# State-space block, GLU, FFN, attention and mixture of experts

A Trainium2 kernel in Tile, and a series of changes to it. Each change is traced through the code, then its result is given.

The kernel runs a 256-token, 1024-wide trunk: an S5 layer, a gated linear unit, an FFN, eight head-pair steps of attention and an eight-expert mixture. Weights pass through the object `ws`, which loads the entries of one list in order into raw buffers with DMAs on `nc.sync`, splits the entries flagged `True` into a high and a low part, and hands them out strictly in list order by `get` or `take`. TensorE accumulates products in PSUM, ScalarE and VectorE evacuate them, and GpSimd applies the layer-norm gain and bias to `x1`. Each expert is worked in `NJ` = 7 chunks of six weight pieces, and where `pas` is zero expert 0 runs under a runtime test on `n0`, with a 64-slot form in `If` and the full 96-slot form in `Else`. Semaphores between engines are generated from the tracked reads and writes of each buffer.

## The inputs

The reference program's inputs, by name, type and shape:

~~~text
x: float32 [1, 256, 1024]
s5_w_in: float32 [1, 1024, 1024]
s5_a_re: float32 [1, 64, 64]
s5_a_im: float32 [1, 64, 64]
s5_log_dt: float32 [1, 64]
s5_b_re: float32 [1, 64, 64, 16]
s5_b_im: float32 [1, 64, 64, 16]
s5_c_re: float32 [1, 64, 16, 64]
s5_c_im: float32 [1, 64, 16, 64]
s5_d: float32 [1, 1024]
s5_w_glu: float32 [1, 1024, 2048]
attn_w_qkv: float32 [1, 1024, 9216]
attn_w_o: float32 [1, 1024, 1024]
rel_bias: float32 [32, 16]
ffn_w1: float32 [1, 1024, 2816]
ffn_w3: float32 [1, 1024, 2816]
ffn_w2: float32 [1, 2816, 1024]
moe_w_router: float32 [1, 1024, 8]
moe_w1: float32 [1, 8, 1024, 3584]
moe_w3: float32 [1, 8, 1024, 3584]
moe_w2: float32 [1, 8, 3584, 1024]
ln_g: float32 [2, 2, 1024]
ln_b: float32 [2, 2, 1024]
~~~

## The kernel

This version passes the check below. Parts that the changes do not touch are left out, as marked.

~~~python
import math
from contextlib import ExitStack
import numpy as np
import concourse.bass as bass
import concourse.tile as tile
from concourse import mybir
from concourse._compat import with_exitstack
F32 = mybir.dt.float32
F32R = mybir.dt.float32r
I32 = mybir.dt.int32
U32 = mybir.dt.uint32
ACTF = mybir.ActivationFunctionType
ALU = mybir.AluOpType
AX = mybir.AxisListType
PSUM = bass.MemoryType.PSUM
DRAM = bass.MemoryType.DRAM
D, S, G, P, C, H = 1024, 256, 64, 64, 16, 16
FF, FE, E = 2816, 3584, 8
NFP = FF // 256
NJ = FE // 512
ALPHA = 4.0 ** 0.25
EPS = 1e-5
NEG = -1e30
MAGIC = 12582912.0
NVEC = 9
GM = (7, 8)
PIECES = 6 * NJ
RANKS = (7, 4, 0, 5, 1, 2, 3, 6)
CAPS = tuple(96 if i == 0 or r < 4 else 64 for i, r in enumerate(RANKS))
GROUPS = ((0,), (1, 2, 3, 4), (5, 6, 7))
SLOTS = max(sum(CAPS[i] for i in g) for g in GROUPS)
def gorder(hp):
    return (1, 2, 0) if hp else (0, 1, 2)
class Stream:
    def __init__(self, nc, seq, raw, pairs):
        self.nc, self.seq = nc, seq
        self.free, self.pairs = list(raw), list(pairs)
# ... lines 38 to 41 left out
    def cuts(self, i, tail):
        if i == 0:
            return [lambda q, c=c: q[:, 1024 * c:1024 * c + 1024] for c in range(2)]
        if i < len(self.seq) - tail:
            return [lambda q: q]
        return [lambda q, c=c: q.rearrange("p (f c) -> p f c", c=1024)[:, :, 512 * c:512 * c + 512] for c in range(2)]
    def load(self):
        while self.free and self.nload < len(self.seq):
            ap, n, _ = self.seq[self.nload]
            if callable(ap):
                ap = ap()
                if ap is None:
                    return
            t = self.free.pop(0)
            for cut in self.cuts(self.nload, 1):
                self.nc.sync.dma_start(out=cut(t[:, 0:n]), in_=cut(ap))
            self.loaded[self.nload] = t
            self.nload += 1
    def add(self, raw=(), pairs=()):
        self.free.extend(raw)
        self.pairs.extend(pairs)
        self.load()
    def state(self):
        return {k: v.copy() if isinstance(v, (list, dict)) else v for k, v in vars(self).items()}
    def set(self, state):
        for k, v in state.items():
            setattr(self, k, v.copy() if isinstance(v, (list, dict)) else v)
    def same(self, state):
        def ids(s):
            return ([id(p) for p in s["free"]], *(sorted((k, id(p)) for k, p in s[n].items()) for n in ("loaded", "ready")),
                    s["nload"], s["cur"])
        return ids(vars(self)) == ids(state)
    def split(self, upto, eng=None):
        while self.nsplit in self.loaded and self.nsplit <= upto:
            i = self.nsplit
            _, n, s = self.seq[i]
            if s:
                if not self.pairs:
                    return
                t = self.loaded.pop(i)
                pair = self.pairs.pop(0)
                hi, lo = pair
                for cut in self.cuts(i, 6):
                    t_, h_, l_ = (cut(q[:, 0:n]) for q in (t, hi, lo))
                    self.nc.scalar.copy(out=h_, in_=t_)
                    (eng or self.nc.vector).tensor_tensor(out=l_, in0=t_, in1=h_, op=ALU.subtract)
                self.ready[i] = pair
                self.back(t)
            else:
                self.ready[i] = self.loaded.pop(i)
            self.nsplit += 1
            self.load()
    def retire(self, buf):
        self.gone.append(buf)
        self.free, self.pairs = ([p for p in q if p is not buf] for q in (self.free, self.pairs))
    def back(self, buf):
        if not any(buf is g for g in self.gone):
            (self.pairs if isinstance(buf, tuple) else self.free).append(buf)
    def release(self):
        for p in self.last:
            self.back(p)
        self.last = []
        self.load()
    def take(self):
        self.split(self.cur)
        self.cur += 1
        return self.ready.pop(self.cur - 1)
    def get(self, ahead=9, hold=False, eng=None):
        if not hold:
            self.release()
        self.split(self.cur + ahead, eng)
        p = self.ready.pop(self.cur)
        self.last.append(p)
        self.cur += 1
        return p
@with_exitstack
def trunk(ctx: ExitStack, tc: tile.TileContext, a, out, dbg=None):
    nc = tc.nc
    ctx.enter_context(tc.manual_schedule())
    V, A, T, Q = nc.vector, nc.scalar, nc.tensor, nc.gpsimd
    def dump(name, ap):
        if dbg and name in dbg:
            nc.gpsimd.dma_start(out=dbg[name], in_=ap)
    def pool(name, bufs=1, **k):
        return tc.tile_pool(name=name, bufs=bufs, reuse_waits="tile", **k)
# ... lines 127 to 129 left out
    dram = ctx.enter_context(tc.tile_pool(name="dram", bufs=1, space=DRAM))
    raw = [ring.tile([128, 2048], F32, name=f"raw{i}") for i in range(4)]
    pairs = []
    seq = []
    for i in range(4):
        seq.append((a["w_in"][i], 2048, False))
    for i in range(8):
        seq.append((a["w_glu"][i], 2048, True))
    for i in range(3 * NFP):
        seq.append((a["ffn"][i], 2048, True))
    for hp in range(8):
        qk = [(a["qk"][3 * hp + g], 2048, True) for g in gorder(hp)]
        v = [(a["wv"][2 * hp + i], 1536, True) for i in range(2)]
        seq += v + qk if hp == 0 else qk + v
    for i in range(4):
        seq.append((a["w_o"][i], 2048, True))
    def gain_bias(i):
        return bass.AP(a["ln"].tensor, i * 2 * D, [[0, 128], [1, 2 * D]])
    first = []
    def piece(i, j):
        if i == 0:
            return a["moe"][j]
        return lambda: a["moe"][first[i] + j] if first else None
    moe_seq = []
    for n in range(E * NJ + 1):
        for m, qs in ((n, range(4)), (n - 1, (4, 5)))[::-1 if n == NJ else 1]:
            if 0 <= m < E * NJ:
                moe_seq += [(piece(m // NJ, 6 * (m % NJ) + q), 2048, False) for q in qs]
    idn = const.tile([128, 160], F32, name="idn")
    ident, ident4 = idn[:, 0:128], idn[:, 128:160]
    uni = const.tile([128, 256], F32, name="uni")
    lnT = const.tile([128, 4, 2, 8], F32, name="lnT")
    ones, iota = uni[:, 0:128], uni[:, 128:256]
    xT = [act.tile([128, 8, S], F32R, name=f"xT{i}") for i in range(2)]
# ... lines 164 to 168 left out
    prm = sp.tile([128, 104], F32, name="prm")
    bb = sq.tile([128, 2, 32, C], F32, name="b_in")
    cc = sq.tile([128, 2, 32, C], F32, name="c_in")
    x0T = sq.tile([128, 8, S], F32, name="x0T")
# ... lines 173 to 177 left out
    A.dma_start(out=cc, in_=a["s5c"])
    ws = Stream(nc, seq + moe_seq, raw, pairs)
    A.dma_start(out=uni, in_=a["uni"][:, 0:256])
    A.dma_start(out=lnT, in_=a["lnT"])
    cnt = [0]
    def tmp(shape=(128, 32), dt=F32):
        cnt[0] += 1
        return sq.tile(list(shape), dt, name=f"t{cnt[0]}")
# ... lines 186 to 192 left out
    def stt(in0, s, in1, op0, op1, o=None):
        o = tmp() if o is None else o
        V.scalar_tensor_tensor(out=o, in0=in0, scalar=s, in1=in1, op0=op0, op1=op1)
        return o
    def tt(in0, in1, op, o=None):
        o = tmp() if o is None else o
        V.tensor_tensor(out=o, in0=in0, in1=in1, op=op)
        return o
    M_, A_, S_ = ALU.mult, ALU.add, ALU.subtract
# ... lines 202 to 298 left out
    def together(*gens):
        gens = list(gens)
        while gens:
            gens = [g for g in gens if next(g, g) is not g]
    tab = sp.tile([128, 2, 32, 64], F32, name="tab")
    tabc, tabs = tab[:, 0], tab[:, 1]
    bpad = sp.tile([128, 2, 32, 2, 32], F32, name="bpad")
    cpad = sp.tile([128, 4, 32, 32], F32, name="cpad")
    bd = [sp.tile([128, 2, 2, 256], F32, name=f"bd{i}") for i in range(2)]
    rtab = [sp.tile([128, 4, 64], F32, name=f"rtab{i}") for i in range(2)]
    dd = sp.tile([128, 8, 128], F32, name="dd")
    d0 = sp.tile([128, 8, 128], F32, name="d0")
    dq = sq.tile([128, 8, 32], F32, name="dq")
# ... lines 312 to 328 left out
    wab = [sq.tile([128, 2, 32, 32], F32, name=f"wab{i}") for i in range(2)]
# ... lines 330 to 340 left out
    def squares():
        yield from square(ct, st, 1, (tabc[:, :, 1], tabs[:, :, 1]))
        for n in (1, 2, 4, 8, 16, 32):
            yield from square(*done[n], 2 * n)
    def double(n):
        w = [q.rearrange("p a j c -> p (a j c)")[:, 0:64 * n].rearrange("p (a j c) -> p a j c", a=2, c=n) for q in wab]
        for o, e in zip(w, done[n]):
            tt(tab[:, :, :, 0:n], e[:, None, :, None].to_broadcast([128, 2, 32, n]), M_, o=o)
        tt(w[0][:, 0], w[1][:, 1], S_, o=tabc[:, :, n:2 * n])
        tt(w[1][:, 0], w[0][:, 1], A_, o=tabs[:, :, n:2 * n])
    fac = {k: [sq.tile([128, 2, 32], F32, name=f"fac{k}{i}") for i in range(2)] for k in "qfa"}
# ... lines 352 to 376 left out
    r2t, cr_c, cr_s = (sp.tile([128, 32], F32, name=f"keep{i}") for i in range(3))
    together(squares(), small())
    uT = sp.tile([128, 8, 2, 128], F32, name="uT")
    ust = sp.tile([128, 16, 128], F32, name="ust")
# ... lines 381 to 385 left out
    def inputs(q, mms=(0, 1)):
        if 0 in mms:
            pu_[q] = ws.get(0).rearrange("p (k c) -> p k c", c=256), py.tile([128, 2, 2, 128], F32, tag="y", name="pu")
# ... lines 389 to 403 left out
    sets = [[sq.tile([128, 2, 32, C], F32, name=f"w{i}{h}") for h in range(2)] for i in range(2)]
    def products(u, x, k):
        w = sets[u]
        for i in range(2):
            tt(x[:, i][:, None].to_broadcast([128, 2, 32, C]), fac[k][i][:, :, :, None].to_broadcast([128, 2, 32, C]), M_, o=w[i])
        tt(w[0], w[1], A_, o=w[0])
    def place(u, ri, dst):
        for h in range(2):
            pp = slice(64 * h, 64 * h + 64)
            A.copy(out=dst[pp, ..., C * h:C * h + C], in_=sets[u][0][pp, ri])
# ... lines 414 to 431 left out
    def direct():
        pd = pt.tile([128, 8, 32], F32, tag="t", name="pd")
# ... lines 434 to 445 left out
    def s5_T(m):
        tp = pt.tile([128, 2, 256], F32, tag="t", name="tp")
# ... lines 448 to 455 left out
    def s5_S(m):
        b = bd[m % 2]
        s = [pS.tile([128, 2, 2, 128], F32, tag=f"s{i}", name=f"s{i}") for i in range(2)]
# ... lines 459 to 464 left out
    def s5_r(m):
        A.copy(out=rtab[m % 2][:, :, 1:64], in_=r2t[:, 4 * m:4 * m + 4, None].to_broadcast([128, 4, 63]))
    def s5_rot(m):
        s = pS_t.pop(m)
        js = slice(4 * m, 4 * m + 4)
        m1 = pm.tile([128, 4, 4, 64], F32, tag="m1", name="m1")
        m2 = pm.tile([128, 4, 4, 64], F32, tag="m2", name="m2")
# ... lines 472 to 475 left out
        g = (pw if m % 2 else pm).tile([128, 2, 2, 4, 64], F32, tag="g", name="g", bufs=1)
# ... lines 477 to 482 left out
    def s5_scan(m):
# ... lines 484 to 486 left out
        for c in range(2):
            if c == 1:
                k1 = pw.tile([128, 4, 4], F32, tag="k1", name="k1")
# ... lines 490 to 501 left out
        p = pw.tile([128, 4, 4, 2, 64], F32, tag="p", name="p", bufs=2)
# ... lines 503 to 515 left out
    def s5_out(m, p):
        y = py.tile([128, 2, 128], F32, tag="y", name="y")
# ... lines 518 to 527 left out
        gt = pw.tile([128, 256], F32, tag="gt", name="gt")
# ... lines 529 to 556 left out
    pairs.extend(tuple(ringp.tile([128, 2048], F32R, name=f"sp{i}_{h}") for h in range(2)) for i in range(2))
    ws.add(pairs=pairs)
    pw = s5.enter_context(pool("s5w", bufs=2, side="right"))
    vecs = dram.tile([H, NVEC, 128], F32, name="vecs")
    skew = dram.tile([64, H, NVEC, 64], F32, name="skew")
    oh = [pw.tile([33, 384 + H], F32, name=f"oh{i}", bufs=1) for i in range(2)]
    def bias_vectors(i):
        vs = pw.tile([H, 384], F32, tag="vs", name="vs")
        o = oh[i % 2]
        pb_ = pt.tile([H, 384], F32, tag="t", name="pb")
# ... lines 567 to 569 left out
    def passes(hl_s, hl_m):
        return ((hl_s[0], hl_m[0]), (hl_s[0], hl_m[1]), (hl_s[1], hl_m[0]))
    glu_o = {}
    def glu(n, vg, hf, pp, tag):
        if hf == 0:
            glu_o[n, vg] = [pp.tile([128, 512], F32, tag=f"{tag}{t}", name="glu") for t in range(2)]
# ... lines 576 to 607 left out
    xx = act2.tile([128, 2 * D], F32, name="xx")
# ... lines 609 to 611 left out
    bts = [ring3.tile([128, 2048], F32, name=f"raw{i}") for i in range(4, 8)]
    gbs = ExitStack()
    gb = gbs.enter_context(pool("gb", side="right")).tile([128, 2 * D], F32, name="gb")
# ... lines 615 to 618 left out
    pairs.append(tuple(ring2.tile([128, 2048], F32R, name=f"sp2_{h}") for h in range(2)))
    xps = ExitStack()
    xp = xps.enter_context(pool("ring2x"))
    pair4 = tuple(xp.tile([128, 2048], F32R, name=f"sp3_{h}") for h in range(2))
    ws.add(pairs=pairs[2:] + [pair4])
    lst = work.tile([128, 2, 2, 6], F32, name="lst", bufs=1)
    lmv = work.tile([128, 2, 2], F32, name="lmv", bufs=1)
    lr_ = work.tile([128, 2, 5], F32, name="lr_", bufs=1)
    mhalf = work.tile([128, 1], F32, name="mhalf", bufs=1)
    Q.memset(mhalf, -0.5)
    def residual(t, n, src):
        for f in residual_steps(t, n, src):
            f()
    def residual_steps(t, n, src):
        xs = x1[t][:, n * 512:n * 512 + 512]
        return [lambda: V.scalar_tensor_tensor(out=xs, in0=xs, scalar=ALPHA, in1=src, op0=M_, op1=A_),
                lambda: V.bn_stats(out=lst[:, t, n, :], in_=xs)]
    def ln_power(t):
        mv, q = lmv[:, t, :], lr_[:, t]
        V.bn_aggr(out=mv, in_=lst[:, t])
        V.tensor_scalar(out=q[:, 0:1], in0=mv[:, 1:2], scalar1=EPS, scalar2=None, op0=A_)
        Q.tensor_tensor(out=q[:, 1:2], in0=q[:, 0:1], in1=mhalf, op=ALU.pow)
    def ln_root(t):
        q = lr_[:, t]
        v, y, w_ = q[:, 0:1], q[:, 1:2], q[:, 2:3]
        V.scalar_tensor_tensor(out=w_, in0=y, scalar=v, in1=y, op0=M_, op1=M_)
        V.tensor_scalar(out=w_, in0=w_, scalar1=-0.5, scalar2=1.5, op0=M_, op1=A_)
        V.tensor_tensor(out=y, in0=y, in1=w_, op=M_)
    def ln_scale(t):
        ln_root(t)
        for n in range(2):
            xs = x1[t][:, n * 512:n * 512 + 512]
            V.tensor_scalar(out=xs, in0=xs, scalar1=lmv[:, t, 0:1], scalar2=lr_[:, t, 1:2], op0=S_, op1=M_)
    def ln_affine(t, eng, gb=gb):
        eng.tensor_tensor(out=x1[t], in0=x1[t], in1=gb[:, 0:D], op=M_)
        eng.tensor_tensor(out=x1[t], in0=x1[t], in1=gb[:, D:2 * D], op=A_)
    def flips(t, pp):
        tr = [pp.tile([128, 4, 128], F32, tag="tr", name="tr") for _ in range(2)]
        for k in range(8):
            T.transpose(tr[k // 4][:, k % 4, :], x1[t][:, k * 128:k * 128 + 128], ident)
        return tr
    def turned(i, t, tr, lnw=None, plain=None):
        cs = slice(t * 128, t * 128 + 128)
        f_ = lnw.tile([128, 8, 128], F32, tag="lnf", name="lnf") if plain is None else plain[:, :, cs]
        for j in range(5):
            if j < 4:
                g_, b_ = ([lnT[:, i, q, k:k + 1] for k in (j, 4 + j)] for q in range(2))
                A.activation(out=f_[:, j, :], in_=tr[0][:, j, :], func=ACTF.Identity, scale=g_[0], bias=b_[0])
                V.tensor_scalar(out=f_[:, 4 + j, :], in0=tr[1][:, j, :], scalar1=g_[1], scalar2=b_[1], op0=M_, op1=A_)
                yield
            if plain is None and j:
                ks = slice(j - 1, j + 4, 4)
                A.copy(out=xT[0][:, ks, cs], in_=f_[:, ks, :])
                V.tensor_tensor(out=xT[1][:, ks, cs], in0=f_[:, ks, :], in1=xT[0][:, ks, cs], op=S_)
                yield
    def weave(main, other):
        for _ in main:
            if other:
                (other.pop(0) or int)()
        for f in filter(None, other):
            f()
    def after(r):
        return [None, None, r[0], None, r[1], None, lambda: ln_power(1), lambda: ln_scale(1)]
    for vg, hf in ((0, 1), (1, 1)) if len(GM) > 1 else ((1, 0), (0, 1), (1, 1)):
        glu(0, vg, hf, pS, "s")
    gws = ExitStack()
    gw = gws.enter_context(pool("gluw", bufs=2))
    def gated(t, n, v):
        sg = gw.tile([128, 512], F32, tag="sg", name="sg")
        A.activation(out=sg, in_=glu_o[n, 1][t], func=ACTF.Sigmoid)
        return [lambda: V.tensor_tensor(out=sg, in0=sg, in1=v, op=M_)] + residual_steps(t, n, sg)
    for t in range(2):
        for f in gated(t, 0, glu_o[0, 0][t]):
# ... lines 692 to 697 left out
    sv = [gw.tile([128, 512], F32, name=f"sv{t}", bufs=1) for t in range(2)]
# ... lines 699 to 701 left out
    glu_o[1, 1] = [pgs[0].tile([128, 512], F32, name=f"gg{t}") for t in range(2)]
# ... lines 703 to 712 left out
    g1 = gated(1, 1, sv[1])
    last = [None, None, g1[0], None, g1[1], None, g1[2], lambda: ln_power(1), lambda: ln_scale(1)]
    fab = ExitStack()
    pab = fab.enter_context(pool("ps_ab", bufs=2, space=PSUM))
# ... lines 717 to 722 left out
    def gated_in(ab):
        sl = fw.tile([128, 2, 256], F32, tag="sl", name="sl")
        A.activation(out=sl, in_=ab[0], func=ACTF.Silu)
        V.tensor_tensor(out=sl, in0=sl, in1=ab[1], op=M_)
        return sl
    def hidden(fp, sl):
        hh = fw.tile([128, 2, 256], F32R, tag="hh", name="hh")
        hl = fw.tile([128, 2, 256], F32R, tag="hl", name="hl")
        A.copy(out=hh, in_=sl)
        V.tensor_tensor(out=hl, in0=sl, in1=hh, op=S_)
        hT[fp] = (hh, hl)
    ab = [pab.tile([128, 2, 256], F32, tag=f"ab{i}", name=f"ab{i}") for i in range(2)]
    w13 = [[q.rearrange("p (k c) -> p k c", c=256) for q in ws.get(1 - i, hold=i == 1)] for i in range(2)]
    for t in range(2):
        cs = slice(t * 128, t * 128 + 128)
        weave(turned(0, t, flips(t, ptn), lnw), last if t == 0 else [])
        if t == 1:
            pgg.close()
            gws.close()
            fw = fws.enter_context(pool("ffnw", bufs=2))
            ws.split(ws.cur + 9)
        for k in korder:
            for i in range(2):
                for ip, (s_, m_) in enumerate(passes([q[:, k, cs] for q in xT], [q[:, k, :] for q in w13[i]])):
                    T.matmul(ab[i][:, t, :], lhsT=s_, rhs=m_, start=(k == 0 and ip == 0), stop=(k == 7 and ip == 2))
    lns.close()
    for t in range(2):
        ln_affine(t, Q)
        dump(f"x1_{t}", x1[t])
    Q.dma_start(out=gb, in_=gain_bias(1))
    h0 = gated_in(ab)
    btab = [q.rearrange("p (h c) -> p h c", h=4) for q in bts]
    for i in range(64):
        Q.dma_start(out=skew[i], in_=vecs[:, :, 63 - i:127 - i])
    for i, b in enumerate(btab):
        hs = slice(4 * i, 4 * i + 4)
        for cl in range(2):
            pp = slice(64 * cl, 64 * cl + 64)
            for c0, b0, nb in ((0, 0, 4), (384, 4, 2)):
                Q.dma_start(out=b[pp, :, c0:c0 + 64 * nb],
                            in_=skew[:, hs, b0 + 1 - cl:b0 + nb + 1 - cl, :].rearrange("t h b s -> t h (b s)"))
            for g in range(2):
                c0 = 256 + 64 * (g ^ cl)
                Q.dma_start(out=b[pp, :, c0:c0 + 64], in_=skew[:, hs, 7 + g, :])
    accs = ExitStack()
    def down_proj(t, n, w, j):
        for f in range(2):
            s2 = [q[:, f, t * 128:t * 128 + 128] for q in hT[j]]
            for ip, (s_, m_) in enumerate(passes(s2, [q[:, f, n * 512:n * 512 + 512] for q in w])):
                T.matmul(acc[t][n], lhsT=s_, rhs=m_, start=(j == 0 and f == 0 and ip == 0),
                         stop=(j == NFP - 1 and f == 1 and ip == 2))
    for fp in range(1, NFP):
        ab = []
        for i in range(2):
            w = [q.rearrange("p (k c) -> p k c", c=256) for q in ws.get()]
            o = pab.tile([128, 2, 256], F32, tag=f"ab{i}", name=f"ab{i}")
            for f in range(2):
                for k in range(8):
                    w_ = [q[:, k, f * 128:f * 128 + 128] for q in w]
                    for ip, (s_, m_) in enumerate(passes(w_, [q[:, k, :] for q in xT])):
                        T.matmul(o[:, f, :], lhsT=s_, rhs=m_, start=(k == 0 and ip == 0), stop=(k == 7 and ip == 2))
            ab.append(o)
            if fp == 1 and i == 0:
                p_ = ptn.tile([128, 2, 256], F32, tag="tr", name="h0")
# ... lines 787 to 790 left out
        if fp == 1:
            trs.close()
            pacc = accs.enter_context(pool("ps_f", space=PSUM, side="right"))
            acc = [[pacc.tile([128, 512], F32, name=f"facc{t}{n}") for n in range(2)] for t in range(2)]
        hidden(fp, gated_in(ab))
        if fp < NFP - 1:
            w = [q.rearrange("p (f c) -> p f c", c=1024) for q in ws.get()]
            for t in range(2):
                for n in range(2):
                    down_proj(t, n, w, fp - 1)
    fab.close()
    w2 = [[q.rearrange("p (f c) -> p f c", c=1024) for q in ws.get(9, hold=i == 1, eng=Q)] for i in range(2)]
    for t, n, i in ((0, 0, 0), (0, 1, 0), (0, 0, 1), (0, 1, 1), (1, 0, 0), (1, 0, 1), (1, 1, 0), (1, 1, 1)):
        down_proj(t, n, w2[i], NFP - 2 + i)
# ... lines 805 to 818 left out
    ov = [pv.tile([128, 512], F32, tag=f"v{t}", name=f"pv{t}")[:, 0:384] for t in range(2)]
    w = [[q[:, 0:1536].rearrange("p (k c) -> p k c", c=384) for q in ws.get(1 - hf, hold=hf == 1)] for hf in range(2)]
    def values(t, kk, w):
        x_ = [q[:, kk, t * 128:t * 128 + 128] for q in xT]
        for ip, (s_, m_) in enumerate(passes(x_, [q[:, kk % 4, :] for q in w])):
            T.matmul(ov[t], lhsT=s_, rhs=m_, start=(kk == 0 and ip == 0), stop=(kk == 7 and ip == 2))
    for t in range(2):
        weave(turned(1, t, flips(t, ptn), lnw),
              [] if t else after(residual_steps(1, 1, acc[1][1])))
        ws.split(ws.cur + 9 * t, V if t else Q)
        for kk in korder:
            values(t, kk, w[kk // 4])
    trs.close()
    accs.close()
    for t in range(2):
        ln_affine(t, Q)
    for t in range(2):
        dump(f"x2_{t}", x1[t])
    gbs.close()
    xps.close()
    ring4 = ctx.enter_context(pool("ring4", side="right"))
    ws.add([ring4.tile([128, 2048], F32, name=f"raw{i}") for i in range(8, 11)])
    oTs = ExitStack()
    oTp = oTs.enter_context(pool("oT", side="right"))
    oT = [oTp.tile([128, 8, 256], F32R, name=f"oT{i}") for i in range(2)]
    with ExitStack() as e:
# ... lines 845 to 851 left out
        qT, kT = ([[None] + [ap_.tile([128, 256], F32, name=f"{n}T{i}{g}") for g in (1, 2)] for i in range(2)] for n in "qk")
        qq, kk_ = (ap_.tile([128, 2, 256], F32R, name=n) for n in ("qq", "kk"))
        ql = ap_.tile([128, 256], F32R, name="ql")
        def undilated(o):
            hs = [slice(64 * h2, 64 * h2 + 64) for h2 in range(2)]
            for h2 in range(2):
                A.mul(out=qq[hs[h2], h2, :], in_=o[hs[h2], 0, :], mul=0.125)
# ... lines 859 to 865 left out
        vt = [[ap_.tile([128, 384], F32, name=f"v{i}{t}") for t in range(2)] for i in range(2)]
        def attn_steps(hp):
            par = hp % 2
            pT = {}
            pr = {}
            def scores(h2, t):
                s = psc.tile([128, 3, 128], F32, tag="sc", name="sc")
# ... lines 873 to 884 left out
                lg = aw.tile([128, 384], F32, tag="lg", name="lg", bufs=2)
                m = aw.tile([128, 4], F32, tag="mx", name="mx", bufs=4)
# ... lines 887 to 894 left out
            def flip(h2, t):
                if t == 0:
                    pT[h2] = aw.tile([128, 3, 2, 128], F32, tag="pT", name="pT")
                p_ = ptr.tile([128, 3, 128], F32, tag="pt", name="pt")
# ... lines 899 to 902 left out
            def pvs():
                o = po.tile([128, 256], F32, tag="o", name="o")
                def mm(h2, c0, c1, lhsT, rhs, start, stop):
                    T.matmul(o[64 * h2:64 * h2 + 64, c0:c1], lhsT=lhsT[:, 64 * h2:64 * h2 + 64], rhs=rhs, start=start,
                             stop=stop, tile_position=(0, 64 * h2), skip_group_check=True)
                for t in range(2):
                    for h2 in range(2):
                        mm(h2, 0, 256, vt[par][t][:, 0:128], pT[h2][:, t].rearrange("p a b -> p (a b)"), t == 0, False)
                for t in range(2):
                    for cl in range(2):
                        for h2 in range(2):
                            c0 = 128 * t + 64 * cl
                            mm(h2, c0, c0 + 64, vt[par][t][:, 128 + 128 * cl:256 + 128 * cl],
                               pT[h2][:, 2, t, 64 * cl:64 * cl + 64], False, True)
                A.copy(out=oT[0][:, hp, :], in_=o)
                V.tensor_tensor(out=oT[1][:, hp, :], in0=o, in1=oT[0][:, hp, :], op=S_)
            U = [(h2, t) for h2 in range(2) for t in range(2)]
            at = {0: (scores, U[0]), 3: (scores, U[1]), 9: (flip, U[0]), 10: (scores, U[2]), 13: (flip, U[1]),
                  14: (scores, U[3]), 18: (flip, U[2]), 22: (flip, U[3]), 26: (pvs, ())}
            st_ = [at.get(i) for i in range(27)]
            for s_ in st_:
                if s_:
                    s_[0](*s_[1])
                    yield True
                else:
                    yield False
        prev = iter(())
        for hp in range(8):
            par = hp % 2
            for g in gorder(hp):
                w = [q.rearrange("p (k c) -> p k c", c=256) for q in ws.get()]
                o = pqk.tile([128, 2, 256], F32, tag="qk", name="qkp")
                for qk in range(2):
                    for k in range(8):
                        w_ = [q[:, k, qk * 128:qk * 128 + 128] for q in w]
                        for ip, (s_, m_) in enumerate(passes(w_, [q[:, k, :] for q in xT])):
# ... lines 939 to 946 left out
            if hp:
                ov = [pv.tile([128, 512], F32, tag=f"v{t}", name=f"pv{t}")[:, 0:384] for t in range(2)]
                for hf in range(2):
                    w = [q[:, 0:1536].rearrange("p (k c) -> p k c", c=384) for q in ws.get()]
                    for k in range(4):
                        for t in range(2):
                            values(t, 4 * hf + k, w)
                        next(prev, None)
            for _ in prev:
                pass
            if hp in (2, 4, 6):
                ws.add(bts[hp // 2 - 1:hp // 2])
            for t, f in ((0, A.copy), (1, V.tensor_copy)):
                v, lo_, hi_ = vt[par][t], slice(0, 64), slice(64, 128)
                f(out=v[lo_, 0:256], in_=ov[t][lo_, 0:256])
                f(out=v[hi_].rearrange("p (a b) -> p a b", b=128)[:, 0:3:2, :],
                  in_=ov[t][hi_, 0:256].rearrange("p (a b) -> p a b", b=128))
                f(out=v[hi_, 128:256], in_=ov[t][lo_, 256:384])
                f(out=v[lo_, 256:384], in_=ov[t][hi_, 256:384])
            prev = attn_steps(hp)
        wo = [[pqk.tile([128, 512], F32, tag="qk", name=f"wo{t}") for t in range(2)],
              [pv.tile([128, 512], F32, tag=f"v{t}", name=f"wp{t}") for t in range(2)]]
        def out_proj(t, n, kk, w):
            x_ = [q[:, kk, t * 128:t * 128 + 128] for q in oT]
            for ip, (s_, m_) in enumerate(passes(x_, [q[:, kk % 4, :] for q in w])):
                T.matmul(wo[n][t], lhsT=s_, rhs=m_, start=(kk == 0 and ip == 0), stop=(kk == 7 and ip == 2))
# ... lines 973 to 998 left out
        x3T = rw.tile([128, 8, 256], F32, name="x3T")
        wr = rw.tile([128, 8, 32], F32, name="wr")
        uni2 = rw.tile([128, 136], F32, name="uni2")
# ... lines 1002 to 1008 left out
        ws.add([p.tile([128, 2048], F32, name=f"raw{i}") for p, r in ((ring5, (11, 12)), (ring6, range(13, 17))) for i in r])
# ... lines 1010 to 1018 left out
        by_e, by_i = (mo.tile([128, 8, 8], F32, name=f"by_{q}") for q in "ei")
        mask, rank, gate = (by_e[:, 2 * q:2 * q + 2] for q in range(3))
        cst = mo.tile([128, 32], F32, name="cst")
        Q.dma_start(out=cst, in_=a["uni"][:, 392:424])
        key, place = (mo.tile([128, 8], F32, name=f"key{q}") for q in range(2))
        cube = mo.tile([128, 8, 8, 8], F32, name="cube")
        cint = mo.tile([1, 10], I32, name="cint")
        Ob = mo.tile([128, 2, SLOTS], F32R, name="O")
        Og = mo.tile([128, 2, 96], F32, name="Og")
        o1, o2 = (mo.tile([128, 2, 8], F32, name=f"top{i}") for i in range(2))
        ex, dn = (mo.tile([128, 2], F32, name=f"ex{i}") for i in range(2))
# ... lines 1030 to 1067 left out
        sml = pr_.tile([128, 512], F32, name="sml")
        lgq = sml[:, 0:256]
        lgp, rk = (sml[:, q:q + 16].rearrange("p (a b) -> p a b", b=8) for q in (256, 272))
        idx = rw.tile([128, 2, 8], U32, name="idx")
        top = rw.tile([128, 2, 8], F32, name="top")
        lgs = rw.tile([128, 256], F32, name="lgs")
        xbs = {}
        def rows(t, hf, pp, tag):
            o = pp.tile([128, 4, 128], F32, tag=tag, name="xb")
            for k in range(4):
                T.transpose(o[:, k, :], x3T[:, 4 * hf + k, t * 128:t * 128 + 128], ident)
            xbs[t, hf] = o.rearrange("p a b -> p (a b)")
        def parts(t, hf):
            c = slice(512 * hf, 512 * hf + 512)
            A.copy(out=xh[0][:, t, c], in_=xbs[t, hf])
            V.tensor_tensor(out=xh[1][:, t, c], in0=xbs[t, hf], in1=xh[0][:, t, c], op=S_)
# ... lines 1084 to 1091 left out
        def best(t):
            V.max(out=top[:, t, :], in_=lgp[:, t, :])
            V.max_index(out=idx[:, t, :], in_max=top[:, t, :], in_values=lgp[:, t, :])
# ... lines 1095 to 1128 left out
    yw = mw.tile([128, 1024], F32, name="yw")
    sls = [mw.tile([128, 384], F32, name=f"sl{i}") for i in range(2)]
    hTs = [mw.tile([128, 3, 128], F32, name=f"h{i}") for i in range(2)]
    ywp = [mw.tile([128, 1024], F32R, name=f"yw{i}") for i in "hl"]
    OTs = [mw.tile([128, 2, 128], F32R, name=f"OT{i}") for i in range(2)]
    OTg = mw.tile([128, 2, 128], F32, name="OTg")
    xes = [mw.tile([128, 8, sum(CAPS[i] for i in g)], F32, name=f"xe{g[0]}") for g in GROUPS[1:]]
    xes.insert(0, xes[1][:, :, 0:CAPS[0]])
    def experts(ws, pas, pyy):
        if pas:
            V.tensor_tensor(out=by_i[:, 2:4, :], in0=by_i[:, 2:4, :], in1=cst[:, None, 24:32].to_broadcast([128, 2, 8]), op=S_)
        with ExitStack() as e:
            pto = None if pas else e.enter_context(pool("ps_to", bufs=1, space=PSUM))
            pools, opened = ExitStack(), []
            def renew():
                nonlocal pa, ptt
                pools.close()
                opened.append(0)
                pa, ptt = (pools.enter_context(pool(f"ps_{n}{pas}_{len(opened)}", bufs=b, space=PSUM)) for n, b in (("a", 1), ("tt", 2)))
            pa = ptt = None
            renew()
            NS = E * NJ
            side, yp, got, ob = [], {}, {}, {}
            def aside():
                if side:
                    side.pop(0)()
            def gather(g):
                c, x_, o_ = sum(CAPS[i] for i in GROUPS[g]), xes[g], Ob
                nk = 1 if g else 2
                def step(kk):
                    pp, tag = (pa, f"a{kk // 2}") if g == 0 and kk % 2 else (ptt, "tt")
                    o = pp.tile([128, nk * c], F32, tag=tag, name="gx").rearrange("p (a b) -> p a b", a=nk)
# ... lines 1161 to 1168 left out
            def back(ee):
                cap, last = CAPS[ee], ee == E - 1 and not pas
                for t in range(2):
                    V.tensor_scalar(out=Og[:, t, :], in0=iota[:, 0:96], scalar1=by_i[:, 2 + t, ee:ee + 1],
                                    scalar2=by_i[:, (4 if last else 0) + t, ee:ee + 1], op0=ALU.is_equal, op1=M_)
                o = ptt.tile([128, 2, 128], F32, tag="tt", name="ot")
                for t in range(2):
                    T.transpose(o[0:cap, t, :], Og[:, t, 0:cap], ident)
                A.copy(out=(OTg if last else OTs[ee % 2])[0:cap], in_=o[0:cap])
            def tiles(o, oc, lhsT, rhs, n, c, start, stop):
                for g in range(128 // n):
                    T.matmul(o[n * g:n * g + n, oc:oc + c], lhsT=lhsT, rhs=rhs[:, c * g:c * g + c], start=start, stop=stop,
                             tile_position=(0, n * g), skip_group_check=True)
            def give(n, i, hf):
                ws.back(got[n, i][hf])
                ws.load()
            def up(n, i, b):
                ee = n // NJ
                g = [q for q in range(3) if ee in GROUPS[q]][0]
                x_, x0 = xes[g], sum(CAPS[q] for q in GROUPS[g] if q < ee)
                if b == 0:
                    got[n, i] = [ws.take() for _ in range(2)]
                    ob[n, i] = pa.tile([128, 384], F32, tag=f"a{i}", name=f"a{i}")
                lo, m, oc = ((0, 64, 0), (64, 32, 256))[b]
                for hf in range(2):
                    w = got[n, i][hf].rearrange("p (k c) -> p k c", c=512)
                    for k in range(4):
                        kk = 4 * hf + k
                        tiles(ob[n, i], oc, x_[:, kk, x0 + lo:x0 + lo + m], w[:, k, :], m, 4 * m, not b and kk == 0, kk == 7)
                    if b or CAPS[n // NJ] == 64:
                        give(n, i, hf)
            def flip(n, q):
                h_ = hTs[n % 2]
                p_ = ptt.tile([128, 3, 128], F32, tag="tt", name="ht")
# ... lines 1203 to 1205 left out
            def down(n, b):
                ee, j = divmod(n, NJ)
                h_ = hTs[n % 2]
                if b == 0:
                    got[n, 2] = [ws.take() for _ in range(2)]
                    if ee not in yp:
                        yp[ee] = [pyy.tile([128, 512 // (i + 1)], F32, tag=f"y{i}", name=f"y{i}") for i in range(2)]
                for hf in range(2):
                    w = got[n, 2][hf].rearrange("p (f c) -> p f c", c=1024)
                    for f in range(2):
                        s_ = h_[:, 2, 64 * hf + 32 * f:64 * hf + 32 * f + 32] if b else h_[:, f, 64 * hf:64 * hf + 64]
                        tiles(yp[ee][b], 0, s_, w[:, f, :], 64 >> b, 512 >> b, j == 0 and hf == 0 and f == 0,
                              j == NJ - 1 and hf == 1 and f == 1)
                    if b or CAPS[ee] == 64:
                        give(n, 2, hf)
            def scatter(ee, t, i, o):
                c, xs = CAPS[ee], x1[t][:, i * 512:i * 512 + 512]
                for q in range(2):
                    T.matmul(o, lhsT=OTs[ee % 2][0:c, t, :], rhs=ywp[q][0:c, 512 * i:512 * i + 512], start=(q == 0), stop=(q == 1))
                V.scalar_tensor_tensor(out=xs, in0=o, scalar=by_i[:, 4 + t, ee:ee + 1], in1=xs, op0=M_, op1=A_)
            def out_steps(ee, y):
# ... lines 1227 to 1231 left out
                return [lambda i=i, t=t: scatter(ee, t, i, (ptt if pas else pto).tile([128, 512], F32, tag="tt" if pas else f"t{t}", name="so"))
                        for i in range(2) for t in range(2)]
            def gated(n, i, c):
# ... lines 1235 to 1237 left out
                else:
                    V.tensor_tensor(out=sl[:, 0:c], in0=sl[:, 0:c], in1=ob[n, 1][:, 0:c], op=M_)
            def chunks(n0, n1, few=False):
                for n in range(n0, n1 + 1):
                    ee, j = divmod(n, NJ)
                    cap, capp = (CAPS[m // NJ] if 0 <= m < NS and not few else 64 for m in (n, n - 1))
                    big, bigp = cap > 64, capp > 64
                    def rest():
                        for i in range(2):
                            if big:
                                up(n, i, 1)
                                gated(n, i, 384)
                            else:
                                for hf in range(2):
                                    give(n, i, hf)
                    if n < n1:
                        up(n, 0, 0)
                        if not big:
                            gated(n, 0, 256)
                    if n0 < n < n1:
                        flip(n - 1, capp // 32)
                    for _ in range(2):
                        aside()
                    if n < n1:
                        up(n, 1, 0)
                        if not big:
                            gated(n, 1, 256)
                    if n == n1 - 1:
                        if big or few:
                            rest()
                        if n == NS - 1 and not spare:
                            nc.sync.dma_start(out=ws.free[0], in_=gain_bias(3))
                            spare.extend(ws.free.pop(0).rearrange("p (a b) -> p a b", a=2) for _ in range(2))
                    if n > n0:
                        down(n - 1, 0)
                        if n == n1 - 1:
                            flip(n, cap // 32)
                        if bigp:
                            down(n - 1, 1)
                        elif few:
                            for hf in range(2):
                                give(n - 1, 2, hf)
                        if (n - 1) % NJ == NJ - 1 and n > NJ:
                            pe = (n - 1) // NJ
                            if pe < E - 1 or pas:
                                side.extend(out_steps(pe, yp.pop(pe)))
                    if (big or few) and n < n1 - 1:
                        rest()
                    if j == 1 and ee == 2:
                        g_ = gather(2)
                        side.extend([lambda f=g_[0]: (one_hots(2), f()), *g_[1:]])
                    if j == 1 and 0 < ee < E - 1:
                        side.append(lambda q=ee + 1: back(q))
            if pas:
                one_hots(0)
            for f in gather(0):
                f()
            yp[0] = [pyy.tile([128, 512 // (i + 1)], F32, tag=f"y{i}", name=f"y{i}") for i in range(2)]
            if pas:
                chunks(0, NJ)
            else:
                gates()
                places()
                order()
                one_hots(1)
                n0 = nc.values_load(cint[0:1, 9:10], min_val=0, max_val=256)
                pools.close()
                state = ws.state()
                with tc.If(n0 < 65) as cmp:
                    renew()
                    V.memset(yp[0][1], 0.0)
                    chunks(0, NJ, True)
                    pools.close()
                end = ws.state()
                ws.set(state)
                with cmp.Else():
                    renew()
                    chunks(0, NJ)
                    pools.close()
                assert ws.same(end)
                renew()
                for t in range(2):
                    Q.tensor_tensor(out=x1[t], in0=xh[0][:, t, :], in1=xh[1][:, t, :], op=A_)
                    A.mul(out=x1[t], in_=x1[t], mul=ALPHA)
            if pas:
                one_hots(1)
            for f in gather(1):
                f()
            side.extend([lambda: back(0), lambda: back(1), *out_steps(0, yp.pop(0))])
            chunks(NJ, NS)
            while side:
                aside()
            pools.close()
            return yp.get(E - 1)
    def final_root(t):
        ln_root(t)
        V.scalar_tensor_tensor(out=lr_[:, t, 2:3], in0=lmv[:, t, 0:1], scalar=-1.0, in1=lr_[:, t, 1:2], op0=M_, op1=M_)
# ... lines 1335 to 1352 left out
    def rows_of(ee, y, i):
        (A.copy if i else V.tensor_copy)(out=yw[0:64, 512 * i:512 * i + 512], in_=y[0][64 * i:64 * i + 64, :])
        if CAPS[ee] > 64:
            for g in (2 * i, 2 * i + 1):
                (V.tensor_copy if i else A.copy)(out=yw[64:96, 256 * g:256 * g + 256], in_=y[1][32 * g:32 * g + 32, :])
    spare = []
    with ExitStack() as e:
# ... lines 1360 to 1366 left out
        so = [[pe.tile([128, 512], F32, name=f"so{t}{i}") for i in range(2)] for t in range(2)]
# ... lines 1368 to 1374 left out
        def add(t, i):
            V.tensor_tensor(out=so[t][i], in0=xs[t][i], in1=so[t][i], op=A_)
            V.bn_stats(out=lst[:, t, i, :], in_=so[t][i])
# ... lines 1378 to 1414 left out
_ORDER = (4 * np.arange(64)[None, :] + np.arange(4)[:, None]).reshape(-1)
def _layout(i):
    def c(x):
        return np.ascontiguousarray(x)
    def kfirst(w, cols):
        k, n = w.shape
        return w.reshape(k // 128, 128, n // cols, cols).transpose(2, 1, 0, 3)
    def halves(w):
        n, p, k, cols = w.shape
        return c(w.reshape(n, p, 2, k // 2, cols).transpose(0, 2, 1, 3, 4).reshape(2 * n, p, k // 2 * cols))
# ... lines 1425 to 1469 left out
def kernel(**inputs):
# ... lines 1471 to 1474 left out
    a = {n: nc.dram_tensor(f"in_{n}", v.shape, F32, kind="ExternalInput").ap() for n, v in arrays.items()}
    out = nc.dram_tensor("out_x", (2, 128, D), F32, kind="ExternalOutput").ap()
# ... lines 1477 to 1483 left out
~~~

## The check

Each version is built for the chip and then run in the instruction-level simulator with its race detector on. The run must end, and the outputs must be finite and agree with the reference within bounds. A version can fail by a data race (a PSUM bank conflict among them), a semaphore race, a deadlock, NaN or inf, wrong values, a read of memory that it has not written, or a refusal by the build. The simulator fills memory that was never written with NaN and refuses most reads of bytes that still belong to an earlier tile. Tile gives a tile its slot at its first write; tiles of one tag take their slots in the order in which the code first writes them, while other ready work may be reordered; a deadlock over slots is found when the kernel is built.

## Change 1, to the kernel above

~~~diff
--- before.py
+++ after.py
@@ -152,7 +152,7 @@
         return lambda: a["moe"][first[i] + j] if first else None
     moe_seq = []
     for n in range(E * NJ + 1):
-        for m, qs in ((n, range(4)), (n - 1, (4, 5)))[::-1 if n == NJ else 1]:
+        for m, qs in ((n, range(4)), (n - 1, (4, 5))):
             if 0 <= m < E * NJ:
                 moe_seq += [(piece(m // NJ, 6 * (m % NJ) + q), 2048, False) for q in qs]
     idn = const.tile([128, 160], F32, name="idn")
@@ -1303,7 +1303,7 @@
                 n0 = nc.values_load(cint[0:1, 9:10], min_val=0, max_val=256)
                 pools.close()
                 state = ws.state()
-                with tc.If(n0 < 65) as cmp:
+                with tc.If(n0 < 1) as cmp:
                     renew()
                     V.memset(yp[0][1], 0.0)
                     chunks(0, NJ, True)
~~~

The change lists the first four pieces of chunk `NJ` before the last two of chunk `NJ - 1` in `moe_seq`, and takes the `tc.If` branch only when `n0` is below 1. Two things are to be checked: whether each `ws.take()` in `up` and `down` receives the piece it multiplies by, and whether the `Else` branch computes expert 0 correctly for every `n0` from 1 to 64.

`NJ` is 3584 // 512 = 7, and `ws.take()` names no piece: it pops `self.ready` at `cur`, so pieces leave in `moe_seq` order. `chunks(0, NJ)` takes four pieces per `n` for n = 0 to 6 and two for `down(n - 1, 0)` for n = 1 to 7, which is 42 takes. The first 40 cover the `up` calls of chunks 0 to 6 and the `down` calls of chunks 0 to 5. Takes 40 and 41, counted from 0, belong to `down(6, 0)`; only then does `chunks(NJ, NS)` take four for chunk 7.

The new list holds chunk 7's pieces 0 to 3 at positions 40 to 43 and chunk 6's pieces 4 and 5 at 44 and 45. So `down(6, 0)` multiplies by pieces 0 and 1 of chunk 7, `up(7, 0, 0)` by 2 and 3, and `up(7, 1, 0)` by chunk 6's 4 and 5. Every piece has 2048 columns, so nothing is refused.

`Else` computes all 96 slots of expert 0 whatever `n0` is, yet it makes the same takes. One chunk of expert 0 and one of expert 1 enter the sums with foreign weights.

Verdict: it gives wrong values.

Result: the version gave wrong values.

~~~text
output 0 (1, 256, 1024): relative error 7.111e-02 (under 2e-2 is asked for); farthest at (0, 118, 248): -1.5159283876419067 for -0.6788141131401062
~~~

## Change 2, to the kernel above

~~~diff
--- before.py
+++ after.py
@@ -138,6 +138,8 @@
     for i in range(3 * NFP):
         seq.append((a["ffn"][i], 2048, True))
     for hp in range(8):
+        if hp == 3:
+            seq.append((lambda: gain_bias(1), 2048, False))
         qk = [(a["qk"][3 * hp + g], 2048, True) for g in gorder(hp)]
         v = [(a["wv"][2 * hp + i], 1536, True) for i in range(2)]
         seq += v + qk if hp == 0 else qk + v
@@ -650,8 +652,9 @@
             xs = x1[t][:, n * 512:n * 512 + 512]
             V.tensor_scalar(out=xs, in0=xs, scalar1=lmv[:, t, 0:1], scalar2=lr_[:, t, 1:2], op0=S_, op1=M_)
     def ln_affine(t, eng, gb=gb):
-        eng.tensor_tensor(out=x1[t], in0=x1[t], in1=gb[:, 0:D], op=M_)
-        eng.tensor_tensor(out=x1[t], in0=x1[t], in1=gb[:, D:2 * D], op=A_)
+        for c in (slice(0, 512), slice(512, 1024)):
+            for f in range(2):
+                eng.tensor_tensor(out=x1[t][:, c], in0=x1[t][:, c], in1=gb[:, f * D:f * D + D][:, c], op=A_ if f else M_)
     def flips(t, pp):
         tr = [pp.tile([128, 4, 128], F32, tag="tr", name="tr") for _ in range(2)]
         for k in range(8):
@@ -825,15 +828,11 @@
     for t in range(2):
         weave(turned(1, t, flips(t, ptn), lnw),
               [] if t else after(residual_steps(1, 1, acc[1][1])))
-        ws.split(ws.cur + 9 * t, V if t else Q)
+        ws.split(ws.cur + 9 * t)
         for kk in korder:
             values(t, kk, w[kk // 4])
     trs.close()
     accs.close()
-    for t in range(2):
-        ln_affine(t, Q)
-    for t in range(2):
-        dump(f"x2_{t}", x1[t])
     gbs.close()
     xps.close()
     ring4 = ctx.enter_context(pool("ring4", side="right"))
@@ -929,6 +928,11 @@
         prev = iter(())
         for hp in range(8):
             par = hp % 2
+            if hp == 3:
+                w = ws.get()
+                for t in range(2):
+                    ln_affine(t, Q, w)
+                    dump(f"x2_{t}", x1[t])
             for g in gorder(hp):
                 w = [q.rearrange("p (k c) -> p k c", c=256) for q in ws.get()]
                 o = pqk.tile([128, 2, 256], F32, tag="qk", name="qkp")
~~~

The change loads `gain_bias(1)` through the stream `ws`, applies the second `ln_affine` in halves at `hp == 3`, and drops the engine argument of one `ws.split`. Two things are to be checked: whether the new entry's place in `seq` matches the order of `ws.get()` calls, and whether `x1` has no reader needing the scaled values between the old place of `ln_affine` and the new one.

The new entry stands in `seq` after the two `wv` entries of hp 2 and before the three `qk` entries of hp 3. The loop gets three `qk` and two `wv` pieces for hp 1 and for hp 2, and at `hp == 3` calls `w = ws.get()` before its `qk` gets, so `cur` is on the entry. `load` calls the lambda and copies 2048 = 2 * `D` columns; the flag `False` makes `split` pass the raw F32 buffer on, and `back` returns a non-tuple to `free`. Its reload is ordered behind Q's tracked reads. `split` without an engine uses `self.nc.vector` for the same subtraction.

`flips(t, ptn)` reads `x1` for both `t` before the old place, and `turned` applies `lnT` itself, so it needs the values without gain and bias. The printed lines from there to `hp == 3` work on `xT`, `oT`, `vt` and other attention tiles; none names `x1`. The attention product reaches `wo` only after the hp loop. Within `ln_affine` each half is multiplied by its columns of `gb[:, 0:D]` and then has its columns of `gb[:, D:2 * D]` added, so both places hold.

Verdict: it passes the check.

Result: the version passed the check.

## Change 3, on top of change 2

~~~diff
--- before.py
+++ after.py
@@ -749,10 +749,6 @@
                 for ip, (s_, m_) in enumerate(passes([q[:, k, cs] for q in xT], [q[:, k, :] for q in w13[i]])):
                     T.matmul(ab[i][:, t, :], lhsT=s_, rhs=m_, start=(k == 0 and ip == 0), stop=(k == 7 and ip == 2))
     lns.close()
-    for t in range(2):
-        ln_affine(t, Q)
-        dump(f"x1_{t}", x1[t])
-    Q.dma_start(out=gb, in_=gain_bias(1))
     h0 = gated_in(ab)
     btab = [q.rearrange("p (h c) -> p h c", h=4) for q in bts]
     for i in range(64):
@@ -767,6 +763,9 @@
             for g in range(2):
                 c0 = 256 + 64 * (g ^ cl)
                 Q.dma_start(out=b[pp, :, c0:c0 + 64], in_=skew[:, hs, 7 + g, :])
+    for t in range(2):
+        ln_affine(t, Q)
+        dump(f"x1_{t}", x1[t])
     accs = ExitStack()
     def down_proj(t, n, w, j):
         for f in range(2):
~~~

The change moves the first `ln_affine` and its dump behind the `skew` and `btab` transfers, and removes the load of `gain_bias(1)` into `gb`. Two things are to be checked: whether every reader of `x1` that needs the affine result still follows `ln_affine` in the code, and whether nothing after the removed `Q.dma_start` reads `gb` for the second gain and bias.

`flips(t, ptn)` reads `x1` for both `t` inside the loop that ends before `lns.close()`, and `turned` applies `lnT` to those transposes, so they need the values without gain and bias. The lines now passed over are `h0 = gated_in(ab)`, 64 transfers into `skew` and 32 into the `btab` views. They name `ab`, `vecs`, `skew` and `bts`, never `x1`. The printed reader that needs the affine result is `residual_steps`, which adds a part of `acc` to `ALPHA` times `x1`. `acc` is created at `fp == 1`, after the new place, and the tracked dependency makes VectorE's residual wait for Q's writes.

In the version it starts from, the second application is `ln_affine(t, Q, w)` at `hp == 3`, and `w` comes from the stream entry `lambda: gain_bias(1)`. Among the printed calls the default `gb` serves only the moved ones. These need the contents that `gb` had at the old place; with the transfer gone, no printed line writes `gb` in between, and `gbs.close()` comes much later. The first application keeps its own gain and bias, and the second never reads the tile `gb`.

Verdict: it passes the check.

Result: the version passed the check.

## Change 4, to the kernel above

~~~diff
--- before.py
+++ after.py
@@ -1303,7 +1303,7 @@
                 n0 = nc.values_load(cint[0:1, 9:10], min_val=0, max_val=256)
                 pools.close()
                 state = ws.state()
-                with tc.If(n0 < 65) as cmp:
+                with tc.If(n0 < 1) as cmp:
                     renew()
                     V.memset(yp[0][1], 0.0)
                     chunks(0, NJ, True)
~~~

The change lowers the bound in the `tc.If` test from `n0 < 65` to `n0 < 1`, so that other values of `n0` run the `Else` branch. Two things are to be checked: whether `chunks(0, NJ)` in `Else` gives expert 0's result for every `n0` from 1 to 64, and whether both branches leave `ws` and `yp[0]` in the state that later code expects.

`CAPS[0]` is 96, and `gather(0)` runs before the test with c = 96, so all 96 columns of `xes[0]` exist in either branch. In `Else`, `chunks(0, NJ)` has `big` true for n = 0 to 6: `up(n, i, 0)` handles slots 0 to 63, `up(n, i, 1)` slots 64 to 95, and `down(n - 1, 1)` fills `yp[0][1]` with four 32-row tiles, the first matmul of each with `start` true. No instruction there uses `n0`. A slot without a token matches no selected token's rank in `back(0)`, and the factor from `mask` is zero for every other token, so its row of `OTs[0]` is zero; 1 to 64 tokens leave more such slots than 65 do, of the same kind.

`rest()` gives each piece back once per branch: by `give` in `If`, inside `up(n, i, 1)` in `Else`, in the same order of `i` and `hf`. `got[n - 1, 2]` goes back after `down(n - 1, 0)` or inside `down(n - 1, 1)`. `assert ws.same(end)` compares `free`, `loaded`, `ready`, `nload` and `cur`. Since `n > NJ` is false throughout, neither branch pops `yp[0]`, so `out_steps(0, yp.pop(0))` finds both tiles written.

Verdict: it passes the check.

Result: the version passed the check.
